# A change to a kernel

A Trainium2 kernel in raw Bass. Each change is traced through the code before it is run; then its result is given, and at the end why.

## The inputs

From the reference program:

~~~python
D_MODEL = 1024
BATCH = 1
SEQ = 512
DEPTH = 1
DEC_BATCH = 8
DEC_SEQ = 4
PAST_LEN = 4096
PAGE_SIZE = 128
HG_HEADS = 8
HG_DK = 128
HG_DV = 128
HG_WIDTH = HG_HEADS * HG_DK
HG_CHUNK = 64
SC_WIDTH = 1024
CONV_W = 3
N_GROUPS = 4
EXPERTS_PER_GROUP = 8
N_EXPERTS = N_GROUPS * EXPERTS_PER_GROUP
TOP_K = 2
D_EXPERT = 256
PLE_DIM = 256
EPS = 1e-6
IN_SIZES = (HG_WIDTH, HG_WIDTH, HG_WIDTH, HG_WIDTH, SC_WIDTH, SC_WIDTH, SC_WIDTH, D_MODEL, D_MODEL)
IN_COLS = 4 * HG_WIDTH + 3 * SC_WIDTH + 2 * D_MODEL
kernel_name = 'hgrn2_shortconv_hiermoe_ple_decode_step'
_drawn_inputs = setup_inputs
def setup_inputs(seed: int = 0) -> dict:
    key = jax.random.key(seed)
    ks = jax.random.split(key, 32)
    nrm = lambda k, shape, s=1.0: jax.random.normal(k, shape, jnp.float32) * s
    gain = lambda k, shape: 1.0 + 0.01 * jax.random.normal(k, shape, jnp.float32)
    return {
        'x_prompt': nrm(ks[0], (BATCH, SEQ, D_MODEL)),
        'x_sample': nrm(ks[1], (DEC_BATCH, DEC_SEQ, D_MODEL)),
        'state_hgrn': nrm(ks[2], (DEPTH, DEC_BATCH, HG_HEADS, HG_DK, HG_DV), 0.5),
        'state_conv': nrm(ks[3], (DEPTH, DEC_BATCH, CONV_W - 1, SC_WIDTH)),
        'p_prompt': nrm(ks[4], (DEPTH, BATCH, SEQ, PLE_DIM)),
        'p_sample': nrm(ks[5], (DEPTH, DEC_BATCH, DEC_SEQ, PLE_DIM)),
        'g_mix': gain(ks[6], (DEPTH, D_MODEL)),
        'w_in': nrm(ks[7], (DEPTH, D_MODEL, IN_COLS), D_MODEL ** -0.5),
        'hg_lower': nrm(ks[8], (DEPTH, HG_WIDTH)),
        'g_hg_out': gain(ks[9], (DEPTH, HG_WIDTH)),
        'w_br_a': nrm(ks[10], (DEPTH, HG_WIDTH, D_MODEL), HG_WIDTH ** -0.5),
        'w_conv': nrm(ks[11], (DEPTH, CONV_W, SC_WIDTH), CONV_W ** -0.5),
        'w_br_b': nrm(ks[12], (DEPTH, SC_WIDTH, D_MODEL), SC_WIDTH ** -0.5),
        'w_out': nrm(ks[13], (DEPTH, D_MODEL, D_MODEL), D_MODEL ** -0.5),
        'g_ffn': gain(ks[14], (DEPTH, D_MODEL)),
        'w_router_group': nrm(ks[15], (DEPTH, D_MODEL, N_GROUPS), D_MODEL ** -0.5),
        'b_router_group': nrm(ks[16], (DEPTH, N_GROUPS), 0.01),
        'w_router_expert': nrm(ks[17], (DEPTH, D_MODEL, N_EXPERTS), D_MODEL ** -0.5),
        'b_router_expert': nrm(ks[18], (DEPTH, N_EXPERTS), 0.01),
        'w_gate': nrm(ks[19], (DEPTH, N_EXPERTS, D_MODEL, D_EXPERT), D_MODEL ** -0.5),
        'w_up': nrm(ks[20], (DEPTH, N_EXPERTS, D_MODEL, D_EXPERT), D_MODEL ** -0.5),
        'w_down': nrm(ks[21], (DEPTH, N_EXPERTS, D_EXPERT, D_MODEL), D_EXPERT ** -0.5),
        'g_ple': gain(ks[22], (DEPTH, D_MODEL)),
        'w_ple_gate': nrm(ks[23], (DEPTH, D_MODEL, D_MODEL), D_MODEL ** -0.5),
        'w_ple_proj': nrm(ks[24], (DEPTH, PLE_DIM, D_MODEL), PLE_DIM ** -0.5),
        'g_final': gain(ks[25], (D_MODEL,)),
    }
def setup_inputs(seed=0):
    import zlib
    import numpy as np
    out = dict(_drawn_inputs(seed))
    spreads = {}
    factors = {'g_hg_out': 21.247,
     'b_router_expert': 9.715,
     'g_ple': 64.0,
     'g_final': 31.052,
     'g_ffn': 5.115,
     'b_router_group': 8.0}
    for name, (base, spread) in spreads.items():
        noise = np.random.default_rng([zlib.crc32(name.encode()), seed]).standard_normal(out[name].shape)
        drawn = base * np.exp(spread * noise) if base else spread * noise
        out[name] = __import__('jax').numpy.asarray(drawn.astype(out[name].dtype))
    for name, factor in factors.items():
        out[name] = (out[name] * factor).astype(out[name].dtype)
    return out
~~~

## The kernel

This version passes the check below. Parts that the changes do not touch are left out, as marked.

~~~python
from contextlib import ExitStack
import numpy as np
import concourse.bass as bass
from concourse import mybir
F32 = mybir.dt.float32
I32 = mybir.dt.int32
U32 = mybir.dt.uint32
U8 = mybir.dt.uint8
ALU = mybir.AluOpType
ACT = mybir.ActivationFunctionType
AX = mybir.AxisListType
P = 128
D = 1024
KT = D // P
# ... lines 15 to 17 left out
T = TP + TS
HF = T // 2
TOK = [128, 128, 128, 128, TS]
NT = len(TOK)
# ... lines 22 to 25 left out
NE, NG, EG = 32, 4, 8
DE = 256
PLE = 256
EPS = 1e-6
CAP = 64
RANKS = 640
UP = 64
FAR = 1 << 20
FREE = 4096
UW = 2 + TP + NB * (TB + 2)
COL = dict(q=0, fg=1024, v=2048, og=3072, cb=4096, cc=5120, ch=6144, ga=7168, gb=8192)
# ... lines 37 to 87 left out
def layer(nc, a, o):
    ev = schedule()
    chunks, chunk_of, pair_order = [], {}, []
    for kind, x in ev:
# ... lines 92 to 98 left out
        elif kind in PAIR_KINDS:
            if kind in ("yb", "ya"):
                src = a["w_br_b" if kind == "yb" else "w_br_a"][0][:, 256 * x:256 * x + 256]
            else:
                src = a["w_in"][0][:, COL[kind] + 256 * x:COL[kind] + 256 * x + 256]
# ... lines 104 to 152 left out
    with ExitStack() as ctx:
        def sb(name, shape, dt=F32):
            return ctx.enter_context(nc.sbuf_tensor(name, shape, dt))
        def sem(name):
            return ctx.enter_context(nc.semaphore(name))
        W = sb("weights", [P, 2, KT, 512])
        arena = sb("arena", [P, sum(s for _, s in MIX)])
# ... lines 160 to 164 left out
        def area(off, size):
            return arena[:, off:off + size]
# ... lines 167 to 180 left out
        TT = [area(at, 16 * HF).rearrange("p (i k t) -> p i k t", i=4, k=4)
              for at in (R["m@"], R["X@"] + 2 * KT * T, R["m@"])]
        assert R["X@"] + 2 * KT * T + 16 * HF <= 17408 and 2 * HF + 3 * UW <= GH * UW
        W_flat = W[:, :, :, :].rearrange("p s k n -> p (s k n)")
        Wc = [W_flat[:, 2048 * i:2048 * i + 2048].rearrange("p (k n) -> p k n", k=KT) for i in range(3)]
        SW = W_flat[:, 6144:8192].rearrange("p (i k n) -> p i k n", i=4, k=4)
        S = R["S"].rearrange("p (c d) -> p c d", c=NC)
# ... lines 188 to 190 left out
        xt = area(R["C@"], NT * D).rearrange("p (n d) -> p n d", n=NT)
        at = R["C@"] + NT * D
        assert at + 2 * D + P <= R["m@"]
        cs = area(at, D)
        tab0 = area(at + D, NE * RANKS * 4 // P).bitcast(I32)
# ... lines 196 to 204 left out
        rows = area(at + 2 * D, P)[0:48, :]
# ... lines 206 to 209 left out
        rs = sb("rstd", [P, NT])
        nw = sb("newton", [P, NT])
        half_r = sb("half_rstd", [P, NT])
# ... lines 213 to 228 stand in the diff
        xgT = [area(at + i * 512, 512).rearrange("p (k t) -> p k t", k=KT) for i in range(2)]
        up = [area(at + D + i * DE, DE) for i in range(2)]
        hid = [area(at + D + 512 + i * DE, DE) for i in range(2)]
        assert at + D + 1024 <= R["C@"]
# ... lines 233 to 235 left out
        xg = [area(at, D), area(R["C@"], D)]
        hidT = [area(at + D + i * P, P).rearrange("p (k t) -> p k t", k=2) for i in range(2)]
        sg = [area(at + D + 2 * P + i * DE, DE) for i in range(2)]
        assert at + D + 2 * P + 2 * DE <= EB[3]
        SL = area(EB[2] + 6144 + D + 512, NT * 2 * CAP).rearrange("p (t k s) -> p t k s", t=NT, k=2)
        RV = area(R["C@"] + NT * PLE + 2 * T, NT * 2 * 4 * NE).rearrange("p (t k j e) -> p t k j e", t=NT, k=2, j=4)
        assert EB[2] + 6144 + D + 512 + NT * 2 * CAP <= R["C@"]
        at = N[1] + 2048
        wr = area(at, KT * 36).rearrange("p (k n) -> p k n", k=KT)
        at += KT * 36
        M = area(EB[3] - 192, NT * NE).rearrange("p (t e) -> p t e", t=NT)
        tb = area(at, NE * 4).bitcast(I32).rearrange("p (e c) -> p e c", e=NE)
# ... lines 248 to 264 left out
        before = area(at + 456, 2 * NE).rearrange("p (k e) -> p k e", k=2)
        at += 456 + 2 * NE
        iota64 = area(at, CAP)
        vl = area(at + CAP, NT * 8).rearrange("p (t k j) -> p t k j", t=NT, k=2)
        at += CAP + NT * 8
        half_rt, gperm = area(at, NE), area(at + NE, KT)
        at += NE + KT
# ... lines 272 to 285 stand in the diff
        x1_dram = nc.dram_tensor("token_rows", [T, D], F32).ap()
        y_dram = nc.dram_tensor("expert_rows", [2 * T, D], F32).ap()
        tab_dram = nc.dram_tensor("route_table", [NE * RANKS, 4], I32).ap()
# ... lines 289 to 306 left out
        dve_state = sem("dve_state")
        x1_loaded, r_loaded = sem("x1_loaded"), sem("router_loaded")
        p_loaded, pt_ready, pt_copied, pp_ready = sem("ple_loaded"), sem("pT_ready"), sem("pT_copied"), sem("ple_proj_ready")
# ... lines 310 to 317 stand in the diff
            b, i = bank_use[key]
            eng.wait_ge(bank_ready[b], i + 1)
            return b, bank_freed[b]
# ... lines 321 to 340 left out
        def rstd(v, link, sums, r):
# ... lines 342 to 344 left out
            for _ in range(3):
# ... lines 346 to 350 left out
                link(v.scalar_tensor_tensor(r, u, 1.5, r, ALU.add, ALU.mult))
        def squares_of(x):
            return GA[:, x, :]
        def tok(t):
            return slice(t * P, t * P + TOK[t])
# ... lines 356 to 365 left out
        def at_half(t, c):
            u = UP * c if TOK[t] <= UP else 0
            return slice(u, u + TOK[t])
        def ple_proj(pe, t, b):
            for k in range(2):
                for c in range(2):
                    ins = nc.tensor.matmul(ps[at_half(t, c), b + c, :], pT[:, k, tok(t)], wpp[:, k, 512 * c:512 * c + 512],
# ... lines 373 to 382 stand in the diff
                for t in range(NT):
                    src = a["x_prompt"][0, t * P:t * P + P, :] if t < 4 else a["x_sample"].rearrange("b t d -> (b t) d")
                    sp.dma_start(xt[0:TOK[t], t, :], src).then_inc(x_loaded[t], 16)
# ... lines 386 to 402 left out
                for i, (kind, x) in enumerate(ev):
# ... lines 404 to 421 left out
                    if (kind, x) == ("ya", 0):
# ... lines 423 to 425 left out
                        for t in range(NT):
                            src = a["x_prompt"][0, t * P:t * P + P, :] if t < 4 else a["x_sample"].rearrange("b t d -> (b t) d")
                            sp.dma_start(x1[0:TOK[t], t, :], src).then_inc(x1_loaded, 16)
# ... lines 429 to 471 left out
            def _(act):
                step, d2a_n = Count(), Count()
                def link(ins):
                    ins.then_inc(act_step, 1)
                    act.wait_ge(act_step, step.next())
# ... lines 477 to 485 left out
                for x in range(NT):
                    n = TOK[x]
                    act.wait_ge(x_loaded[x], 16)
                    nc.scalar.activation(R["X"][0:n, 0:D], xt[0:n, x, :], ACT.Square, accum_out=ss[0:n, x:x + 1]).then_inc(a2d, 1)
# ... lines 490 to 494 left out
                for kind, x in ev:
# ... lines 496 to 508 left out
                    elif kind == "v":
# ... lines 510 to 514 left out
                        if TOK[t] <= UP:
                            link(nc.scalar.activation(V[0:TOK[t], t, 0:256], ps[0:TOK[t], b, 0:256], ACT.Copy))
                            nc.scalar.activation(V[0:TOK[t], t, 256:512], ps[UP:UP + TOK[t], b, 0:256], ACT.Copy).then_inc(freed, 1)
# ... lines 518 to 588 left out
            def _(dve):
                v = nc.vector
                step, a2d_n = Count(), Count()
                def link(ins):
                    ins.then_inc(dve_step, 1)
                    dve.wait_ge(dve_step, step.next())
# ... lines 595 to 611 left out
                def add_up(kind, p, role):
# ... lines 613 to 616 left out
                    if role == "P2":
                        taken(dve, ("P1", kind, p))
                        v.tensor_tensor(lo0, ps[:, b, 0:HF], E[:, 0, :], ALU.add).then_inc(freed, 1)
                    elif role == "P6":
                        v.tensor_tensor(hi1, ps[:, b, 0:HF], E[:, 0, :], ALU.add).then_inc(freed, 1)
# ... lines 622 to 625 left out
                    elif role == "P3":
                        v.tensor_tensor(hi0, ps[:, b, 0:HF], hi0, ALU.add).then_inc(freed, 1)
                    elif role == "P7":
                        v.tensor_tensor(lo1, ps[:, b, 0:HF], hi1, ALU.add).then_inc(freed, 1)
                        taken(dve, ("P7", kind, p))
                        v.tensor_tensor(hi1, lo1, E[:, 1, :], ALU.add).then_inc(quad_done, 1)
                    elif role == "P4":
                        dve.wait_ge(quad_done, pair_no[kind, p] + 1)
                        v.tensor_tensor(lo1, ps[:, b, 0:HF], lo1, ALU.add).then_inc(freed, 1)
# ... lines 635 to 639 left out
                for kind, x in ev:
# ... lines 641 to 662 left out
                    elif kind == "T":
                        src, t4 = (hT, C, oT)[x], TT[x]
# ... lines 665 to 674 left out
                    elif kind == "gates":
# ... lines 676 to 687 left out
                        for h in range(GH):
                            for c in range(NC):
                                s = slice(c * P, c * P + P)
                                v.tensor_tensor_scan(cum[:, h, s], ones[:, :], qc[:, h, s], 0.0, ALU.mult,
                                                     ALU.add).then_inc(dve_step, 1)
                                step.next()
                            v.tensor_tensor_scan(cum[:, h, TP:T], keep[:, :], qc[:, h, TP:T], 0.0, ALU.mult,
                                                 ALU.add).then_inc(dve_step, 1)
# ... lines 696 to 737 left out
                    elif kind == "lev":
# ... lines 739 to 747 left out
                        one, two = ((lambda y: y[:, :, 0, :]), (lambda y: y[:, :, 1, :])) if hs <= 2 else \
# ... lines 749 to 751 left out
                        v.tensor_tensor(one(k4), mid, one(x4), ALU.subtract).then_inc(d2a, 1)
# ... lines 753 to 801 left out
                    elif kind == "stD":
# ... lines 803 to 806 left out
                        for i in range(2):
                            b, freed = full(dve, ("si", x, i))
                            y = S0[:, s, 4 * i:4 * i + 4, :]
                            v.tensor_tensor(y, y, ps[:, b, :].rearrange("p (b d) -> p b d", b=4), ALU.add).then_inc(freed, 1)
# ... lines 811 to 876 left out
            def _(pe):
                mm, tr = nc.tensor.matmul, nc.tensor.transpose
# ... lines 879 to 894 left out
                for kind, x in ev:
# ... lines 896 to 906 left out
                    elif kind == "pr":
# ... lines 908 to 916 left out
                        src, t4, w = (hT, C, oT)[s], TT[s], Wc[buf_of[chunk_of[of, p][0]]]
# ... lines 918 to 1019 left out
                    elif kind == "stat":
# ... lines 1021 to 1023 left out
                        for s in range(2):
                            b = empty(("stat", x, s))
                            mm(ps[:, b, 0:HF], ones[:, :], squares_of(x)[:, s * HF:s * HF + HF], start=True, stop=True).then_inc(bank_ready[b], 1)
# ... lines 1027 to 1043 left out
        x1_out, root_ready, wr_ready = sem("x1_rows_out"), sem("root_ready"), sem("router_weights_scaled")
        ORDER = (NT - 1, 0, 1, 2, 3)
        wo_ready, h2t_ready, h2t_copied, lg_ready = sem("wo_ready"), sem("h2t_ready"), sem("h2t_copied"), sem("logits_ready")
        exp_asked, exp_done, m_ready, rank_ready = sem("exp_asked"), sem("exp_done"), sem("chosen_ready"), sem("rank_ready")
        rec_ready, rec_out, table_sum = sem("rec_ready"), sem("rec_out"), sem("table_summed")
# ... lines 1049 to 1054 stand in the diff
                nc.gpsimd.indirect_dma_start(
                    out=tab_dram, out_offset=bass.IndirectOffsetOnAxis(ap=slot[0:n, t, k:k + 1], axis=0),
                    in_=rec[0:n, t, k, :], in_offset=None).then_inc(rec_out, 16)
        with nc.Block() as block:
            @block.sync
            def _(sp):
                for e in (1, 2, 3):
                    load_gate_up(sp, e)
                    load_down(sp, e)
                for i, t in enumerate(ORDER):
# ... lines 1065 to 1073 stand in the diff
            def _(pool):
                nc.gpsimd.memset(xg[0], 0.0).then_inc(xg_zero, 1)
                pool.wait_ge(tab_set, 16)
# ... lines 1077 to 1082 stand in the diff
                def project(i, cols):
                    t, b = ORDER[i], 2 * (i % 2)
                    if i >= 2:
                        pe.wait_ge(x1_ready, i - 1)
                    for k in range(KT):
                        for s in cols:
                            ins = mm(ps[at_half(t, s), b + s, :], m[:, k, tok(t)], W[:, s, k, :], start=(k == 0), stop=(k == KT - 1))
                    if 1 in cols:
                        ins.then_inc(wo_ready, 1)
                def route(i):
# ... lines 1093 to 1096 left out
                    for k in range(KT):
                        ins = tr(ps[:, 4 + k // 4, (k % 4) * P:(k % 4) * P + n], x1[0:n, t, k * P:k * P + P], ident[0:n, 0:n])
# ... lines 1099 to 1114 left out
                def own_rank(i):
                    t, n = ORDER[i], TOK[ORDER[i]]
                    pe.wait_ge(m_ready, i + 1)
                    mm(ps[0:n, 7, 0:NE], tri[0:n, 0:n], M[0:n, t, :], start=(i == 0), stop=True).then_inc(rank_ready, 1)
# ... lines 1119 to 1160 left out
            def _(act):
                step = Count()
                def link(ins):
                    ins.then_inc(step2["act"], 1)
                    act.wait_ge(step2["act"], step.next())
                def norm(i):
# ... lines 1167 to 1170 left out
                    nc.scalar.activation(xg[1][0:n, :], x1[0:n, t, :], ACT.Square, accum_out=ss[0:n, t:t + 1]).then_inc(r_ready, 1)
# ... lines 1172 to 1191 left out
            def _(dve):
                v = nc.vector
                step = Count()
                def link(ins):
                    ins.then_inc(step2["dve"], 1)
                    dve.wait_ge(step2["dve"], step.next())
                dve.wait_ge(x1_loaded, NT * 16)
# ... lines 1199 to 1209 left out
                def residual(i):
# ... lines 1211 to 1213 left out
                    if n <= UP:
                        link(v.tensor_copy(moved[0:n], ps[at_half(t, 1), b + 1, :]))
                        link(v.tensor_tensor(y[:, 0], y[:, 0], ps[0:n, b, :], ALU.add))
                        v.tensor_tensor(y[:, 1], y[:, 1], moved[0:n], ALU.add).then_inc(x1_ready, 1)
                    else:
                        v.tensor_tensor(y, y, ps[0:n, b:b + 2, :], ALU.add).then_inc(x1_ready, 1)
# ... lines 1220 to 1223 left out
                def choose(i):
# ... lines 1225 to 1245 left out
                    v.tensor_tensor(M[0:n, t, :], oh[0:n, 0, :], oh[0:n, 1, :], ALU.add).then_inc(m_ready, 1)
                def place(i):
# ... lines 1248 to 1260 left out
                    link(v.tensor_reduce(rf[0:n, 13:15], before[0:n], AX.X, ALU.add))
                    v.tensor_tensor(SL[0:n, t], iota64[0:n, :].unsqueeze(1).to_broadcast([n, 2, CAP]),
                                    rf[0:n, 13:15].unsqueeze(2).to_broadcast([n, 2, CAP]), ALU.is_equal).then_inc(slots_ready, 1)
                    link(v.scalar_tensor_tensor(slot[0:n, t, :], rf[0:n, 7:9], float(RANKS), rf[0:n, 13:15], ALU.mult, ALU.add))
# ... lines 1265 to 1269 left out
                for i in range(NT):
                    choose(i)
                    if 0 < i < NT - 1:
                        residual(i + 1)
                    place(i)
# ... lines 1275 to 1290 stand in the diff
        ht_ready, ht_copied, dn_ready = sem("hidT_ready"), sem("hidT_copied"), sem("down_ready")
        yo_a, yo_v = sem("rows_copied_act"), sem("rows_copied_dve")
        y_out = [sem(f"expert_rows_out{i}") for i in range(2)]
# ... lines 1294 to 1298 left out
        def keep_proj(act, t):
            act.wait_ge(pp_ready, t + 1)
            nc.scalar.activation(ppr[t][0:TOK[t], 0:512], ps[at_half(t, 0), PPB[t], :], ACT.Copy).then_inc(pp_half, 1)
            act.wait_ge(pp_half, t + 1)
            nc.scalar.activation(ppr[t][0:TOK[t], 512:1024], ps[at_half(t, 1), PPB[t] + 1, :], ACT.Copy).then_inc(pp_copied, 1)
        def load_rows(sp, t, landed):
            rows = y_dram.rearrange("(k t) d -> t k d", k=2)[tok(t)]
            sp.dma_start(yk[t][0:TOK[t]], rows).then_inc(landed, 16)
# ... lines 1307 to 1325 stand in the diff
                    load_rows(sp, t, y_in[t])
            @block.gpsimd
            def _(pool):
                zero, bound = pool.to_reg(0), pool.alloc_register("bound")
                def gather(e):
                    s = e % 2
                    if e >= 2:
                        pool.wait_ge(t_ready, e - 1)
                    pool.reg_add(bound, zero, T - 1)
                    nc.gpsimd.indirect_dma_start(out=xg[s][0:CAP], out_offset=None, in_=x1_dram,
                                                 in_offset=bass.IndirectOffsetOnAxis(ap=tb[0:CAP, e, 0:1], axis=0),
                                                 bounds_check=bound, oob_is_err=False).then_inc(gathered[s], 16)
                def scatter(e):
                    s = e % 2
                    pool.wait_ge(yo_a, e + 1)
                    pool.wait_ge(yo_v, e + 1)
                    pool.reg_add(bound, zero, 2 * T - 1)
# ... lines 1343 to 1350 stand in the diff
                        gather(e + 3)
                    scatter(e)
                pool.wait_ge(rec_out, 16 * 2 * NT)
            @block.tensor
            def _(pe):
                mm, tr = nc.tensor.matmul, nc.tensor.transpose
                def turn(e):
                    s = e % 2
                    pe.wait_ge(gathered[s], 16 * (e // 2 + 1))
                    if e:
                        pe.wait_ge(t_copied, e)
                    for k in range(KT):
                        ins = tr(ps[:, k // 4, (k % 4) * P:(k % 4) * P + CAP], xg[s][0:CAP, k:D:KT], ident[0:CAP, 0:CAP])
# ... lines 1364 to 1388 stand in the diff
                turn(1)
                gate_up(0)
                for e in range(NE):
                    pe.wait_ge(hid_ready, e + 1)
                    for k in range(2):
                        ins = tr(ps[:, 6, k * P:k * P + CAP], hid[e % 2][0:CAP, k:DE:2], ident[0:CAP, 0:CAP])
# ... lines 1395 to 1400 left out
                pe.wait_ge(pp_loaded, 16)
# ... lines 1402 to 1404 left out
            def _(act):
                def gate(e):
# ... lines 1407 to 1410 left out
                    nc.scalar.activation(sg[s][0:CAP], ps[0:CAP, 2 + s, 0:DE], ACT.Tanh,
                                         scale=half_rt[0:CAP, e:e + 1]).then_inc(tanh_done, 1)
                    nc.scalar.activation(up[s][0:CAP], ps[UP:UP + CAP, 2 + s, 0:DE], ACT.Copy,
                                         scale=tb[0:CAP, e:e + 1, 3].bitcast(F32)).then_inc(up_copied, 1)
                def rows_out(e):
                    s = e % 2
                    act.wait_ge(dn_ready, e + 1)
                    if e >= 2:
                        act.wait_ge(y_out[s], 16 * (e // 2))
                    nc.scalar.activation(yo[s][:, 0:512], ps[0:CAP, 4, :], ACT.Copy).then_inc(yo_a, 1)
# ... lines 1421 to 1428 left out
            def _(dve):
                v = nc.vector
                def copy_t(e):
# ... lines 1432 to 1435 left out
                    v.tensor_tensor(xgT[s], ps[:, 0:2, :].rearrange("p s (k t) -> p (s k) t", k=4)[:, :, 0:CAP],
                                    gperm.unsqueeze(2).to_broadcast([P, KT, CAP]), ALU.mult).then_inc(t_copied, 1)
                def gate(e):
                    s = e % 2
                    dve.wait_ge(tanh_done, e + 1)
                    v.tensor_scalar(sg[s][0:CAP], sg[s][0:CAP], 0.5, 0.5, ALU.mult, ALU.add).then_inc(vstep, 1)
# ... lines 1442 to 1448 left out
                    v.scalar_tensor_tensor(hid[s][0:CAP], sg[s][0:CAP], tb[0:CAP, e:e + 1, 2].bitcast(F32),
                                           up[s][0:CAP], ALU.mult, ALU.mult).then_inc(hid_ready, 1)
                def rows_out(e):
                    s = e % 2
                    dve.wait_ge(dn_ready, e + 1)
                    if e >= 2:
                        dve.wait_ge(y_out[s], 16 * (e // 2))
                    v.tensor_copy(yo[s][:, 512:1024], ps[UP:UP + CAP, 5, :]).then_inc(yo_v, 1)
# ... lines 1457 to 1459 left out
                for e in range(NE):
                    dve.wait_ge(ht_ready, e + 1)
                    if e >= 2:
                        dve.wait_ge(dn_ready, e - 1)
                    v.tensor_copy(hidT[e % 2], ps[:, 6, 0:DE].rearrange("p (k t) -> p k t", k=2)[:, :, 0:CAP]).then_inc(ht_copied, 1)
# ... lines 1465 to 1469 left out
        f_w, f_tab, f_xg, f_y, f_rows, f_half = (sem("more_" + n) for n in ("weights", "table", "gathered", "stored", "rows_in", "half_root"))
        f_t, f_tc, f_gu, f_tanh, f_hid, f_ht, f_hc, f_dn, f_yo, f_v = (sem("more_" + n) for n in (
            "transposed", "copied", "gate_up", "tanh", "hid", "hidT", "hidT_copied", "down", "rows", "dve_step"))
        BLOCKS = (T - CAP + P - 1) // P
        with nc.If(over > 0):
            with nc.Block() as block:
                @block.sync
                def _(sp):
                    def blocks(e):
                        for b in range(BLOCKS):
                            if not (isinstance(e, int) and b == 0):
                                sp.wait_ge(f_y, 16 * BLOCKS * e + 16 * b)
                            if b == 0:
# ... lines 1483 to 1489 stand in the diff
                        sp.wait_ge(y_in[t], 16)
                    blocks(0)
                    with sp.Fori(1, NE) as e:
# ... lines 1493 to 1498 left out
                def _(pool):
                    zero, bound = pool.to_reg(0), pool.alloc_register("more_bound")
                    with pool.Fori(0, NE * BLOCKS) as j:
                        pool.wait_ge(f_tab, 16 * j + 16)
                        pool.reg_add(bound, zero, T - 1)
                        nc.gpsimd.indirect_dma_start(out=xg[0], out_offset=None, in_=x1_dram,
                                                     in_offset=bass.IndirectOffsetOnAxis(ap=ftab[:, 0:1], axis=0),
                                                     bounds_check=bound, oob_is_err=False).then_inc(f_xg, 16)
                        pool.wait_ge(f_yo, j + 1)
                        pool.reg_add(bound, zero, 2 * T - 1)
                        nc.gpsimd.indirect_dma_start(out=y_dram, out_offset=bass.IndirectOffsetOnAxis(ap=ftab[:, 1:2], axis=0),
                                                     in_=xg[0], in_offset=None, bounds_check=bound,
                                                     oob_is_err=False).then_inc(f_y, 16)
                @block.tensor
                def _(pe):
                    mm, tr = nc.tensor.matmul, nc.tensor.transpose
                    with pe.Fori(0, NE * BLOCKS) as j:
                        pe.wait_ge(f_xg, 16 * j + 16)
                        for k in range(KT):
                            ins = tr(ps[:, k // 4, (k % 4) * P:(k % 4) * P + P], xg[0][:, k:D:KT], ident[:, :])
                        ins.then_inc(f_t, 1)
                        pe.wait_ge(f_tc, j + 1)
                        for k in range(KT):
                            for u, w in enumerate((wg, wu)):
                                ins = mm(ps[:, 2 + u, 0:DE], xgT_f[:, k, :], w[0][:, k, :], start=(k == 0), stop=(k == KT - 1))
                        ins.then_inc(f_gu, 1)
                        pe.wait_ge(f_hid, j + 1)
                        for k in range(2):
                            ins = tr(ps[:, 6, k * P:k * P + P], hid[0][:, k:DE:2], ident[:, :])
                        ins.then_inc(f_ht, 1)
# ... lines 1529 to 1535 stand in the diff
                def _(act):
                    with act.Fori(0, NE * BLOCKS) as j:
                        act.wait_ge(f_gu, j + 1)
                        act.wait_ge(f_half, j + 1)
                        nc.scalar.activation(sg[0], ps[:, 2, 0:DE], ACT.Tanh, scale=fhalf).then_inc(f_tanh, 1)
                @block.vector
                def _(dve):
                    v = nc.vector
                    with dve.Fori(0, NE * BLOCKS) as j:
# ... lines 1545 to 1550 left out
                        v.tensor_scalar(sg[0], sg[0], 0.5, 0.5, ALU.mult, ALU.add).then_inc(f_v, 1)
                        dve.wait_ge(f_v, 3 * j + 1)
                        v.scalar_tensor_tensor(sg[0], ps[:, 2, 0:DE], ftab[:, 3:4].bitcast(F32), sg[0], ALU.mult, ALU.mult).then_inc(f_v, 1)
# ... lines 1554 to 1556 left out
                        v.scalar_tensor_tensor(hid[0], sg[0], ftab[:, 2:3].bitcast(F32), ps[:, 3, 0:DE], ALU.mult,
                                               ALU.mult).then_inc(f_hid, 1)
                        dve.wait_ge(f_ht, j + 1)
                        v.tensor_copy(hidT_f, ps[:, 6, 0:DE].rearrange("p (k t) -> p k t", k=2)).then_inc(f_hc, 1)
                        dve.wait_ge(f_dn, j + 1)
                        v.tensor_copy(xg[0].rearrange("p (s d) -> p s d", s=2), ps[:, 4:6, :]).then_inc(f_yo, 1)
# ... lines 1563 to 1568 left out
        with nc.Block() as block:
            @block.sync
            def _(sp):
                for t in range(NT):
# ... lines 1573 to 1575 left out
                    sp.dma_start(dst, out3[t % 2][0:n, :]).then_inc(y_stored[t % 2], 16)
# ... lines 1577 to 1579 left out
            def _(pe):
                mm, tr = nc.tensor.matmul, nc.tensor.transpose
# ... lines 1582 to 1591 left out
                pe.wait_ge(ple_w, 32)
# ... lines 1593 to 1609 left out
            def _(act):
                def rms(t, done):
                    n = TOK[t]
                    nc.scalar.activation(squares[0:n, :], x1[0:n, t, :], ACT.Square, accum_out=ss[0:n, t:t + 1]).then_inc(done, 1)
# ... lines 1614 to 1636 left out
            def _(dve):
                v = nc.vector
                step = Count()
                def link(ins):
                    ins.then_inc(step3["dve"], 1)
                    dve.wait_ge(step3["dve"], step.next())
                def experts_in(t):
                    n, x = TOK[t], x1[0:TOK[t], t, :]
                    dve.wait_ge(y_in[t], 16)
                    link(v.tensor_tensor(x, x, yk[t][0:n, 0, :], ALU.add))
                    v.tensor_tensor(x, x, yk[t][0:n, 1, :], ALU.add).then_inc(x2_ready, 1)
# ... lines 1648 to 1652 left out
                def turned(t):
                    n = TOK[t]
                    dve.wait_ge(h3t_ready, t + 1)
                    if t >= 2:
                        dve.wait_ge(pg_ready, t - 1)
# ... lines 1658 to 1663 stand in the diff
                    scale_of(t)
                for t in range(NT):
                    n, x = TOK[t], x1[0:TOK[t], t, :]
# ... lines 1667 to 1670 left out
                    s = s3[t % 2][0:n, :]
                    dve.wait_ge(pp_copied, t + 1)
                    link(v.scalar_tensor_tensor(s, s, 1.0, ppr[t][0:n, :], ALU.add, ALU.mult))
                    v.scalar_tensor_tensor(x, s, 0.5, x, ALU.mult, ALU.add).then_inc(x3_ready, 1)
# ... lines 1675 to 1680 left out
                    v.scalar_tensor_tensor(out3[t % 2][0:n, :], x, rs[0:n, t:t + 1], gfin[0:n, :], ALU.mult, ALU.mult).then_inc(out_ready, 1)
_INS = ['x_prompt', 'x_sample', 'state_hgrn', 'state_conv', 'p_prompt', 'p_sample', 'g_mix', 'w_in', 'hg_lower',
        'g_hg_out', 'w_br_a', 'w_conv', 'w_br_b', 'w_out', 'g_ffn', 'w_router_group', 'b_router_group',
        'w_router_expert', 'b_router_expert', 'w_gate', 'w_up', 'w_down', 'g_ple', 'w_ple_gate', 'w_ple_proj',
        'g_final']
_OUTS = [("y_prompt", (1, TP, D)), ("y_sample", (NB, TB, D)), ("hgrn_prompt", (1, 1, NH, DK, DK)),
# ... lines 1687 to 1708 left out
    arrays, ins, outs = {}, {}, {}
# ... lines 1710 to 1720 left out
~~~

## The check

Each version is built for the chip and then run in the instruction-level simulator with its race detector on. The run must end, and the outputs must be finite and agree with the reference within bounds. A version can fail by a data race, a semaphore race, a deadlock, NaN or inf, wrong values, a read of memory that it has not written, or a refusal by the build. The simulator fills memory that was never written with NaN and refuses most reads of bytes that still belong to an earlier tile.

## Change 1, to the kernel above

~~~diff
--- before.py
+++ after.py
@@ -213,16 +213,21 @@
         El = sb("exp_last", [P, GH, NC + NB])
         eps = sb("eps", [P, 2])
         tails = area(R["U@"], D)
+        NBUF = 7
         EB = [0, 6144, 17408, 30216]
         N = (R["m@"] + 1792, R["m@"] + 3840, R["tmp@"] - 960)
         parts = [[area(at + 2048 * i, 2048) for i in range(3)] for at in (EB[2], EB[1], EB[3])] + [[area(at, 2048) for at in N]]
         parts += [[area(EB[0] + 2048 * i, 2048) for i in range(3)], [W_flat[:, 2048 * i:2048 * i + 2048] for i in range(3)]]
+        X1 = EB[1] + 6144
+        parts += [[area(X1 + 2048 * i, 2048) for i in range(2)]]
         wg, wu = ([b[i].rearrange("p (k n) -> p k n", k=KT) for b in parts] for i in range(2))
-        wdn = [b[2].rearrange("p (k n) -> p k n", k=2) for b in parts]
+        wdn = [b[2].rearrange("p (k n) -> p k n", k=2) for b in parts[0:6]]
+        wdn = [[w[:, k, :] for k in range(2)] for w in wdn] + [[area(X1 + 4096, D), area(EB[2] + 6144, D)]]
+        wdn_whole = [b[2].rearrange("p (k n) -> p k n", k=2) for b in parts[0:6]]
         assert EB[3] + 6144 <= N[0] and N[1] == N[0] + 2048 and N[1] + 2048 + 1088 <= N[2] and N[2] + 2048 <= R["tmp@"] + 2 * T
         assert EB[2] == EB[1] + 6144 + NT * D and EB[0] + 6144 == EB[1]
         assert EB[0] + 6144 <= R["Q@"] and EB[2] + 6144 <= R["U@"] and EB[3] == R["oT@"] and EB[3] + 4096 <= R["m@"]
-        x1 = area(EB[1] + 6144, NT * D).rearrange("p (n d) -> p n d", n=NT)
+        x1 = area(X1, NT * D).rearrange("p (n d) -> p n d", n=NT)
         at = EB[2] + 6144
         h2T = area(at, D).rearrange("p (k t) -> p k t", k=KT)
         moved = area(at + D, 512)
@@ -272,14 +277,16 @@
         assert at <= N[2]
         yo = [x[UP:UP + CAP] for x in xg]
         wpp = W_flat[:, 6144:8192].rearrange("p (k n) -> p k n", k=2)
-        gfin = area(N[1], D)
-        wpg = [area(EB[c], 4096).rearrange("p (k n) -> p k n", k=KT) for c in (3, 0)]
-        s3, squares = [area(4096 + i * D, D) for i in range(2)], area(EB[1] + 4096, D)
-        ppr = [W_flat[:, t * D:t * D + D] for t in range(NT)]
+        gfin = area(EB[0] + 4096, D)
+        wpg = [x.rearrange("p (k n) -> p k n", k=KT) for x in (area(EB[0], 4096), W_flat[:, 0:4096])]
+        squares = area(EB[0] + 5120, D)
+        s3 = [area(EB[1] + 4096 + i * D, D) for i in range(2)]
         yk_at = [EB[2] + i * D for i in range(6)] + [EB[1] + i * D for i in range(4)]
         yk = [area(yk_at[2 * t], 2 * D).rearrange("p (k d) -> p k d", k=2) for t in range(NT)]
-        h3T = [area(EB[3] + (4 + i) * D, D).rearrange("p (k t) -> p k t", k=KT) for i in range(2)]
-        out3 = [area(EB[3] + (6 + i) * D, D) for i in range(2)]
+        ppr = [area(EB[3] + t * D, D) for t in range(NT)]
+        h3T = [area(EB[3] + (5 + i) * D, D).rearrange("p (k t) -> p k t", k=KT) for i in range(2)]
+        out3 = [area(EB[3] + (7 + i) * D, D) for i in range(2)]
+        assert N[0] == EB[3] + 6144 and N[1] == N[0] + 2048
         xgT_f = area(EB[1], D).rearrange("p (k t) -> p k t", k=KT)
         hidT_f = area(EB[1] + D, 2 * P).rearrange("p (k t) -> p k t", k=2)
         ps = ctx.enter_context(nc.psum_tensor("ps", [P, 8, 512], F32))
@@ -310,8 +317,8 @@
         pp_copied, gf_loaded = sem("ple_proj_copied"), sem("g_final_loaded")
         ple_w = sem("ple_gate_loaded")
         pp_loaded = sem("ple_proj_loaded")
-        gu_loaded = [sem(f"gate_up_loaded{i}") for i in range(6)]
-        dn_loaded = [sem(f"down_loaded{i}") for i in range(6)]
+        gu_loaded = [sem(f"gate_up_loaded{i}") for i in range(NBUF)]
+        dn_loaded = [sem(f"down_loaded{i}") for i in range(NBUF)]
         tab_ready, tab_set = sem("empty_table_ready"), sem("table_set")
         tails_ready, tails_out = sem("tails_ready"), sem("tails_out")
         def full(eng, key):
@@ -373,10 +380,15 @@
                                            start=(k == 0), stop=(k == 1))
             ins.then_inc(pp_ready, 1)
         def load_gate_up(sp, e):
-            sp.dma_start(wg[e % 6], a["w_gate"][0, e].rearrange("(p k) n -> p k n", k=KT)).then_inc(gu_loaded[e % 6], 16)
-            sp.dma_start(wu[e % 6], a["w_up"][0, e].rearrange("(p k) n -> p k n", k=KT)).then_inc(gu_loaded[e % 6], 16)
+            sp.dma_start(wg[e % NBUF], a["w_gate"][0, e].rearrange("(p k) n -> p k n", k=KT)).then_inc(gu_loaded[e % NBUF], 16)
+            sp.dma_start(wu[e % NBUF], a["w_up"][0, e].rearrange("(p k) n -> p k n", k=KT)).then_inc(gu_loaded[e % NBUF], 16)
         def load_down(sp, e):
-            sp.dma_start(wdn[e % 6], a["w_down"][0, e].rearrange("(p k) n -> p k n", k=2)).then_inc(dn_loaded[e % 6], 16)
+            src = a["w_down"][0, e].rearrange("(p k) n -> p k n", k=2)
+            if e % NBUF < 6:
+                sp.dma_start(wdn_whole[e % NBUF], src).then_inc(dn_loaded[e % NBUF], 16)
+            else:
+                for k in range(2):
+                    sp.dma_start(wdn[e % NBUF][k], src[:, k, :]).then_inc(dn_loaded[e % NBUF], 16)
         with nc.Block() as block:
             @block.sync
             def _(sp):
@@ -1049,6 +1061,8 @@
         slots_ready = sem("slots_ready")
         step2 = {k: sem(f"{k}_step2") for k in ("act", "dve")}
         xg_zero = sem("token_rows_zeroed")
+        gathered = [sem(f"gathered{i}") for i in range(2)]
+        rows_named = sem("table_rows_named")
         def keep_slots(t):
             n = TOK[t]
             for k in range(2):
@@ -1065,9 +1079,12 @@
                     sp.wait_ge(x1_ready, i + 1)
                     sp.dma_start(x1_dram[tok(t), :], x1[0:TOK[t], t, :]).then_inc(x1_out, 16)
                 sp.wait_ge(wo_ready, NT)
-                for e in (4, 5):
-                    load_gate_up(sp, e)
-                    load_down(sp, e)
+                load_gate_up(sp, 4)
+                load_down(sp, 4)
+                load_gate_up(sp, 5)
+                sp.wait_ge(gathered[0], 16)
+                sp.wait_ge(gathered[1], 16)
+                load_down(sp, 5)
                 sp.dma_start(wpp, a["w_ple_proj"][0].rearrange("(k p) n -> p k n", p=P)).then_inc(pp_loaded, 16)
                 sp.wait_ge(x1_out, 16 * NT)
             @block.gpsimd
@@ -1077,6 +1094,14 @@
                 for i, t in enumerate(ORDER[0:NT - 1]):
                     pool.wait_ge(rec_ready, i + 1)
                     keep_slots(t)
+                zero, bound = pool.to_reg(0), pool.alloc_register("first_bound")
+                pool.reg_add(bound, zero, T - 1)
+                pool.wait_ge(x1_out, 16 * NT)
+                pool.wait_ge(rows_named, 1)
+                for e in range(2):
+                    nc.gpsimd.indirect_dma_start(out=xg[e][0:CAP], out_offset=None, in_=x1_dram,
+                                                 in_offset=bass.IndirectOffsetOnAxis(ap=tb[0:CAP, e, 0:1], axis=0),
+                                                 bounds_check=bound, oob_is_err=False).then_inc(gathered[e], 16)
             @block.tensor
             def _(pe):
                 mm, tr = nc.tensor.matmul, nc.tensor.transpose
@@ -1275,16 +1300,15 @@
                     if 0 < i < NT - 1:
                         root(i + 1)
                 dve.wait_ge(table_sum, 1)
-                link(v.tensor_scalar(tb[0:CAP, :, 0:2].rearrange("p e c -> p c e"),
-                                     ps[0:CAP, 2, 0:2 * NE].rearrange("p (c e) -> p c e", c=2), float(FREE), None, ALU.add))
+                v.tensor_scalar(tb[0:CAP, :, 0:2].rearrange("p e c -> p c e"),
+                                ps[0:CAP, 2, 0:2 * NE].rearrange("p (c e) -> p c e", c=2), float(FREE), None,
+                                ALU.add).then_inc(rows_named, 1)
                 link(v.tensor_copy(tb[0:CAP, :, 2:4].bitcast(F32).rearrange("p e c -> p c e"),
                                    ps[0:CAP, 2, 2 * NE:4 * NE].rearrange("p (c e) -> p c e", c=2)))
                 link(v.tensor_scalar(half_rt[0:CAP, :], ps[0:CAP, 2, 3 * NE:4 * NE], 0.5, None, ALU.mult))
                 dve.wait_ge(rank_ready, NT + 1)
                 link(v.tensor_reduce(rf[:, 15:16], ps[:, 3, 0:NE], AX.X, ALU.max))
                 link(v.tensor_scalar(flag, rf[0:1, 15:16], float(CAP), None, ALU.is_gt))
-        gathered = [sem(f"gathered{i}") for i in range(2)]
-        g_idx, s_idx = sem("gather_index"), sem("scatter_index")
         t_ready, t_copied = sem("xg_transposed"), sem("xgT_copied")
         gu_ready, tanh_done, hid_ready = sem("gate_up_ready"), sem("tanh_done"), sem("hid_ready")
         up_copied = sem("up_copied")
@@ -1307,19 +1331,24 @@
         with nc.Block() as block:
             @block.sync
             def _(sp):
-                for e in range(NE - 6):
+                load_gate_up(sp, NBUF - 1)
+                load_down(sp, NBUF - 1)
+                for e in range(NE - NBUF):
                     sp.wait_ge(gu_ready, e + 1)
-                    load_gate_up(sp, e + 6)
+                    load_gate_up(sp, e + NBUF)
                     if e:
                         sp.wait_ge(dn_ready, e)
-                        load_down(sp, e + 5)
-                sp.wait_ge(dn_ready, NE - 6)
+                        load_down(sp, e + NBUF - 1)
+                sp.wait_ge(dn_ready, NE - NBUF)
                 load_down(sp, NE - 1)
                 for c in range(2):
-                    sp.wait_ge(dn_ready, NE - 5 + 2 * c)
-                    if c:
+                    sp.wait_ge(dn_ready, NE - NBUF + 1 + c)
+                    sp.dma_start(wpg[c], a["w_ple_gate"][0][:, 512 * c:512 * c + 512].rearrange("(k p) n -> p k n", p=P)).then_inc(ple_w, 16)
+                    if c == 0:
                         sp.dma_start(gfin, a["g_final"].unsqueeze(0).to_broadcast([P, D])).then_inc(gf_loaded, 16)
-                    sp.dma_start(wpg[c], a["w_ple_gate"][0][:, 512 * c:512 * c + 512].rearrange("(k p) n -> p k n", p=P)).then_inc(ple_w, 16)
+                sp.wait_ge(dn_ready, NE - NBUF + 3)
+                for t in range(NT):
+                    sp.dma_start(x1[0:TOK[t], t, :], x1_dram[tok(t), :]).then_inc(x1_loaded, 16)
                 for s in range(2):
                     sp.wait_ge(y_out[s], 16 * (NE // 2))
                 for t in range(NT):
@@ -1343,8 +1372,7 @@
                     nc.gpsimd.indirect_dma_start(out=y_dram, out_offset=bass.IndirectOffsetOnAxis(ap=tb[0:CAP, e, 1:2], axis=0),
                                                  in_=yo[s], in_offset=None,
                                                  bounds_check=bound, oob_is_err=False).then_inc(y_out[s], 16)
-                for e in range(3):
-                    gather(e)
+                gather(2)
                 keep_slots(ORDER[NT - 1])
                 for e in range(NE):
                     if e + 3 < NE:
@@ -1364,25 +1392,25 @@
                     ins.then_inc(t_ready, 1)
                 def gate_up(e):
                     s = e % 2
-                    pe.wait_ge(gu_loaded[e % 6], 32 * (e // 6 + 1))
+                    pe.wait_ge(gu_loaded[e % NBUF], 32 * (e // NBUF + 1))
                     pe.wait_ge(t_copied, e + 1)
                     if e >= 2:
                         pe.wait_ge(hid_ready, e - 1)
                     for k in range(KT):
                         for u, w in enumerate((wg, wu)):
-                            ins = mm(ps[u * UP:u * UP + CAP, 2 + s, 0:DE], xgT[s][:, k, :], w[e % 6][:, k, :],
+                            ins = mm(ps[u * UP:u * UP + CAP, 2 + s, 0:DE], xgT[s][:, k, :], w[e % NBUF][:, k, :],
                                      start=(k == 0), stop=(k == KT - 1))
                     ins.then_inc(gu_ready, 1)
                 def down(e):
                     s = e % 2
-                    pe.wait_ge(dn_loaded[e % 6], 16 * (e // 6 + 1))
+                    pe.wait_ge(dn_loaded[e % NBUF], (16 if e % NBUF < 6 else 32) * (e // NBUF + 1))
                     pe.wait_ge(ht_copied, e + 1)
                     if e:
                         pe.wait_ge(yo_a, e)
                         pe.wait_ge(yo_v, e)
                     for k in range(2):
                         for c in range(2):
-                            ins = mm(ps[c * UP:c * UP + CAP, 4 + c, :], hidT[s][:, k, :], wdn[e % 6][:, k, 512 * c:512 * c + 512],
+                            ins = mm(ps[c * UP:c * UP + CAP, 4 + c, :], hidT[s][:, k, :], wdn[e % NBUF][k][:, 512 * c:512 * c + 512],
                                      start=(k == 0), stop=(k == 1))
                     ins.then_inc(dn_ready, 1)
                 turn(0)
@@ -1483,7 +1511,7 @@
                                 one = bass.ds(e, 1)
                                 sp.dma_start(wg[0], a["w_gate"][0][one].rearrange("e (p k) n -> p (e k) n", k=KT)).then_inc(f_w, 16)
                                 sp.dma_start(wu[0], a["w_up"][0][one].rearrange("e (p k) n -> p (e k) n", k=KT)).then_inc(f_w, 16)
-                                sp.dma_start(wdn[0], a["w_down"][0][one].rearrange("e (p k) n -> p (e k) n", k=2)).then_inc(f_w, 16)
+                                sp.dma_start(wdn_whole[0], a["w_down"][0][one].rearrange("e (p k) n -> p (e k) n", k=2)).then_inc(f_w, 16)
                                 sp.wait_ge(f_w, 48 * e + 48)
                             sp.dma_start(ftab, tab_dram[bass.ds(RANKS * e + P * b + CAP, P), :]).then_inc(f_tab, 16)
                     for t in range(NT):
@@ -1529,7 +1557,7 @@
                         pe.wait_ge(f_hc, j + 1)
                         for k in range(2):
                             for c in range(2):
-                                ins = mm(ps[:, 4 + c, :], hidT_f[:, k, :], wdn[0][:, k, 512 * c:512 * c + 512],
+                                ins = mm(ps[:, 4 + c, :], hidT_f[:, k, :], wdn[0][k][:, 512 * c:512 * c + 512],
                                          start=(k == 0), stop=(k == 1))
                         ins.then_inc(f_dn, 1)
                 @block.scalar
@@ -1658,6 +1686,7 @@
                     v.tensor_tensor(h3T[t % 2][:, :, 0:n], ps[:, 0:2, :].rearrange("p s (k t) -> p (s k) t", k=4)[:, :, 0:n],
                                     gain[:, 16:24].unsqueeze(2).to_broadcast([P, 8, n]), ALU.mult).then_inc(h3t_copied, 1)
                 dve.wait_ge(gf_loaded, 16)
+                dve.wait_ge(x1_loaded, 2 * 16 * NT)
                 for t in range(2):
                     experts_in(t)
                     turned(t)
~~~

### Trace

1. The diff in order.
- Layout: `NBUF = 7`; a seventh buffer of gate and up weights at `X1`, its down weights in two halves at `X1 + 4096` and `EB[2] + 6144`; `wdn` becomes lists of halves, with `wdn_whole` for slots 0 to 5.
- Tail layout: `gfin`, `wpg`, `squares`, `s3`, `ppr`, `h3T`, `out3` move.
- `gu_loaded`, `dn_loaded` grow to seven; the loaders use `e % NBUF`, and slot 6 takes two down DMAs.
- Block 2: `gathered` declared earlier, `rows_named` added; SP waits on both gathers before `load_down(sp, 5)`; Pool issues gathers 0 and 1.
- Block 2 vector: the first `tb` write increments `rows_named` instead of linking; `g_idx`, `s_idx` go.
- Expert block SP: loads slot 6 at once, new waits, `wpg`/`gfin` order, `x1` reloaded from `x1_dram`.
- Pool there: only `gather(2)` up front.
- PE: indices by `NBUF`, down wait of 32 in slot 6. The overflow path takes `wdn_whole[0]` and `wdn[0][k]`.
- Block 4 vector: waits `x1_loaded` for `2 * 16 * NT`.

2. Columns of the buffers. EB = [0, 6144, 17408, 30216]. Slot 0: 17408 to 23552. Slot 1: 6144 to 12288. Slot 2: 30216 to 36360. Slot 4: 0 to 6144. Slot 5: `W_flat` 0 to 6144. X1 = 12288, and `x1` covers 12288 to 17408. Slot 6: gate 12288 to 14336, up 14336 to 16384, down half 0 16384 to 17408, all inside `x1`. Down half 1 is `area(EB[2] + 6144, D)`, columns 23552 to 24576.

3. Who else owns columns 23552 to 24576? The lines run `at = EB[2] + 6144`, `h2T = area(at, D)`, `moved = area(at + D, 512)`, and the hunk's sixteen old lines end there, at line 228. Line 229 follows directly: `xgT = [area(at + i * 512, 512)... for i in range(2)]`. So `at` is still 23552: `xgT[0]` is 23552 to 24064 and `xgT[1]` is 24064 to 24576. The two together are exactly `wdn[6][1]`. `h2T` is dead after routing, but `xgT` is an expert-phase buffer. `up` and `hid` begin at 24576 and stay clear.

4. Does some wait keep the two uses apart? Expert block, SP: its first lines are `load_gate_up(sp, NBUF - 1)` and `load_down(sp, NBUF - 1)`, e = 6, with no wait before them. The second down DMA is `sp.dma_start(wdn[6][1], src[:, 1, :])` into 128 partitions of 23552 to 24576. Vector: `v.tensor_tensor(xgT[s], ps[...], ..., ALU.mult).then_inc(t_copied, 1)`, run for e = 0 into 23552 to 24064. Its PSUM input comes from `turn(0)`, which waits `gathered[0]` at 16, already met. PE then reads `xgT[0]` in `gate_up(0)` after `t_copied` 1 and `gu_loaded[0]` 32. None of these lines concerns `dn_loaded[6]`; its first reader is `down(6)`, at 32.

5. Could the hidden head of `copy_t` (lines 1432 to 1435) hold a wait that orders the DMA? Even so, it would not preserve the contents. With the load first, `copy_t(0)` to `copy_t(5)` write over the down weights before `down(6)` reads them. With the load late, it destroys an `xgT` that `gate_up` is reading. Later trips have the same conflict: e = 13 loads after `gu_ready` and `dn_ready` of earlier experts, while `xgT[0]` and `xgT[1]` go on alternating; e = 20 and 27 likewise. On the printed lines SP's DMA and VectorE's write have no order: a write-write race from the first expert. The Trainium skill's page on the DMA engines says that a dependent access needs the completion semaphore, and only `down(6)` takes it.

6. Does the rest of slot 6 collide as well? `x1` was written by the vector engine in block 2 and stored; SP waits `x1_out` at 16 * NT before that block ends, so loading into `x1` in the next block has its order. The reload waits `dn_ready` for NE - 7 + 3 = 28, thus experts 0 to 27 are down; 27 is slot 6's last user (6, 13, 20, 27). That closes half 0 and `x1`.

7. Are the early PLE loads safe? `wpg[0]`, 0 to 4096, waits `dn_ready` 26, experts 0 to 25; slot 4's last is 25. `gfin` at 4096 to 5120 falls in the same slot. `wpg[1]`, `W_flat` 0 to 4096, waits 27, and slot 5's last is 26. Both close. `ppr` starts at EB[3], 30216, slot 2 and beyond; slot 2 and 3 last users are 30 and 31, and `keep_proj`'s PE part waits are partly left out, so that one is not decided here.

8. Slot counts: `gu_loaded[6]` takes 32 per visit, `dn_loaded[6]` 32 per visit against `32 * (e // 7 + 1)`; e = 13 asks 64. Load order: trip e = 0 loads gate of 7 after `gu_ready` 1; trip e = 24 loads gate of 31 and down of 30; then down of 31 after `dn_ready` 25. Every expert is loaded once and the counts agree.

9. Early gathers: Pool waits `x1_out` 80 and `rows_named` 1, the latter attached to the write of `tb` columns 0 and 1. The next write goes to columns 2 and 3, so the gather's index bytes are settled. `xg[0]` was zeroed on Pool with `xg_zero`; `turn(0)` and `turn(1)` see `gathered` at 16 each, and `gather(2)` raises the first to 32. No cycle: Pool's waits need SP's row stores and vector's table, and SP waits for gathers only after those stores are issued.

10. `x1_loaded`: five loads in block 1 give 80, five reloads 160, equal to `2 * 16 * 5`. This closes.

11. Forecast. Counts and the other overlays hold, while `wdn[6][1]` and the pair of `xgT` buffers share all 1024 columns. The load at the head of the expert block and the first `copy_t` are unordered, so the race detector should report it in the first expert trips, ahead of the wrong values that would also follow.

Verdict before the run: it fails with a data race (chance of passing: 4 in 100).

### Result

The version failed with a data race.

~~~text
RaceCondition: Single-core race (core 0)
WRITE(arena) without proper synchronization with prior op WRITE(arena) which is DVE instruction #1022, but this WRITE is only synchronized with DVE instructions through #1021. The current op is SDMA packets on HWDGE queue of SP (qSPDynamicHW) engines 0,1,2,3,4,5,6,7,8,9,10,11,12,13,14,15 (#122 on engine 0).
Prior Instruction I-8757 : DVE TensorTensor wait:S[xg_transposed]>=1 out=[dt.float32@arena_set+23552:[[43592, 128], [1, 512]]] in=[dt.float32@ps_set:[[4096, 128], [128, 8], [1, 64]], dt.float32@arena_set+41528:[[43592, 128], [1, 8], [0, 64]]] op=AluOpType.mult  update:S[xgT_copied]++1
Current Instruction I-6864 :  SP DMACopy out=[dt.float32@arena_set+23552:[[43592, 128], [1, 1024]]] in=[dt.float32@in_w_down_set+1573888:[[2048, 128], [1, 1024]]] queue=qSPDynamicHW mode=Copy oob_is_err=True cce_op=AluOpType.bypass single_packet=False ant_dge_precooked=True  update:S[down_loaded6]+=16
~~~

## Trying a fix

Steps 3 to 5 found it: `wdn[6][1]` is the message's 1024 columns at 23552, and DVE #1022 is `copy_t(0)` writing `xgT[0]` there. The half needs columns free throughout; `wpp`'s first 1024 serve if its load waits until expert 27 is down.

~~~diff
--- before.py
+++ after.py
@@ -223,5 +223,5 @@
         wg, wu = ([b[i].rearrange("p (k n) -> p k n", k=KT) for b in parts] for i in range(2))
         wdn = [b[2].rearrange("p (k n) -> p k n", k=2) for b in parts[0:6]]
-        wdn = [[w[:, k, :] for k in range(2)] for w in wdn] + [[area(X1 + 4096, D), area(EB[2] + 6144, D)]]
+        wdn = [[w[:, k, :] for k in range(2)] for w in wdn] + [[area(X1 + 4096, D), W_flat[:, 6144:7168]]]
         wdn_whole = [b[2].rearrange("p (k n) -> p k n", k=2) for b in parts[0:6]]
         assert EB[3] + 6144 <= N[0] and N[1] == N[0] + 2048 and N[1] + 2048 + 1088 <= N[2] and N[2] + 2048 <= R["tmp@"] + 2 * T
@@ -1086,5 +1086,4 @@
                 sp.wait_ge(gathered[1], 16)
                 load_down(sp, 5)
-                sp.dma_start(wpp, a["w_ple_proj"][0].rearrange("(k p) n -> p k n", p=P)).then_inc(pp_loaded, 16)
                 sp.wait_ge(x1_out, 16 * NT)
             @block.gpsimd
@@ -1348,4 +1347,5 @@
                         sp.dma_start(gfin, a["g_final"].unsqueeze(0).to_broadcast([P, D])).then_inc(gf_loaded, 16)
                 sp.wait_ge(dn_ready, NE - NBUF + 3)
+                sp.dma_start(wpp, a["w_ple_proj"][0].rearrange("(k p) n -> p k n", p=P)).then_inc(pp_loaded, 16)
                 for t in range(NT):
                     sp.dma_start(x1[0:TOK[t], t, :], x1_dram[tok(t), :]).then_inc(x1_loaded, 16)
~~~

The half leaves `xgT` for `W_flat` 6144 to 7168, beside slot 5. Slot 6's last user is expert 27, so `dn_ready` at 28 frees the columns before `wpp` lands. `pp_loaded` still gets one increment of 16, and PE's wait stands after its expert loop, so no cycle appears. The remaining risks are a left-out user of that part of `W_flat`, and an overlay fault in the moved tail buffers that the first stop hid, likeliest in `ppr`. Chance of passing: 82 in 100.

The patched version passed the check.

The run confirms that slot 6's down half in `W_flat[:, 6144:7168]` and the later `wpp` load pass together; the hunks were not run apart, and the patched version was not run on a chip. It cures the fault: the two buffers no longer share bytes. The seventh slot and the early gathers stay. Given up is the load of `wpp` in block 2, which now waits for `dn_ready` 28.

## Why change 1 failed

A buffer loaded ahead must own its columns until its last reader is done. Before the change no weight slot reached the columns of `xgT`, so SP's loads needed no order against `copy_t`.

A chip would be harmed: by the code, `copy_t(0)` to `copy_t(6)` write bytes that the load also writes, all before `down(6)` reads them, since `gate_up(6)` waits for `t_copied` 7; and the Trainium skill's DMA page gives only the completion semaphore as ordering. The chip outcome is not run.

The trace in hindsight. The forecast was right. Steps 3 and 4 decided it, and the result confirms the write-write pair.

In step 7 the last users 30 and 31 of slots 2 and 3 stand under `e % NBUF`, but "slot 2 and beyond" is wrong for `ppr`: its five buffers of 1024 columns from 30216 end at 35336, inside slot 2, which ends at 36360.

Step 5 could not see the head of `copy_t`; the message shows the wait of `copy_t(0)` on `xg_transposed` and reports that nothing orders the SP load after that write. Step 7 left the `ppr` writes undecided on left-out lines; the patched version keeps that placement, so the check accepts it.

To carry over. When a new weight slot is placed at a fixed arena offset, list every other view over those columns that is used while the slot is loaded or read. The two must not hold data at the same time, and the last access of the one must be ordered before the first write of the other, for instance by a wait.
